# A change to a kernel

A Trainium2 kernel in raw Bass. Each change is traced through the code before it is run; then its result is given, and at the end why.

## The inputs

From the reference program:

~~~python
D_MODEL = 1024
BATCH = 1
SEQ = 512
DEPTH = 1
N_BRANCH = 4
MIX = D_MODEL // 4
ML_HEADS = 4
ML_DH = MIX // ML_HEADS
ML_CHUNK = 64
GLA_HEADS = 4
GLA_DH = MIX // GLA_HEADS
GLA_RANK = 16
GLA_TAU = 16.0
GLA_CHUNK = 16
CONF_WIDTH = 31
SC_WIDTH = 3
FFN_WIDTH = 3
FFN_HIDDEN = ((8 * D_MODEL // 3 + 255) // 256) * 256
EPS = 1e-6
IN_SPLITS = (
    ("ml_q", MIX), ("ml_k", MIX), ("ml_v", MIX), ("ml_o", MIX),
    ("ml_i", ML_HEADS), ("ml_f", ML_HEADS),
    ("gla_q", MIX), ("gla_k", MIX), ("gla_v", MIX), ("gla_r", MIX), ("gla_a", GLA_RANK),
    ("conf", 2 * MIX),
    ("sc", 3 * MIX),
    ("gate", N_BRANCH * D_MODEL),
)
IN_WIDTH = sum(w for _, w in IN_SPLITS)
POOL_WIDTH = D_MODEL // 2
POOL_GROUPS = 4
POOL_GROUP_DIM = POOL_WIDTH // POOL_GROUPS
POOL_WINDOWS = (2, 4, 8, 16)
N_HEADS = 8
HEAD_DIM = 64
ATTN_WIDTH = N_HEADS * HEAD_DIM
ROT_DIM = HEAD_DIM // 4
ROPE_THETA = 500000.0
IDX_HEADS = 8
IDX_DIM = 64
TOPK_MAX = 256
Q_BLOCK = 128
def setup_inputs(seed=0):
    out = dict(first_inputs(seed))
    for name, value in second_inputs(seed + 1).items():
        if name != "x":
            out[name + "_2"] = value
    return out
def setup_inputs(seed=0):
    import zlib
    import numpy as np
    out = dict(_drawn_inputs(seed))
    spreads = {}
    factors = {'tm_post_g': 3.066,
     'cm_post_g': 3.112,
     'ml_i_bias': 64.0,
     'ml_norm_g': 7.443,
     'gla_a_bias': 6.866,
     'gla_norm_g': 6.089,
     'conf_dw_b': 8.0,
     'conf_ln_g': 6.412,
     'conf_ln_b': 34.152,
     'conf_out_b': 25.09,
     'merge_gate_b': 8.0,
     'conv_b_2': 4.422,
     'norm_mix_g_2': 2.955,
     'norm_ffn_g_2': 3.384}
    for name, (base, spread) in spreads.items():
        noise = np.random.default_rng([zlib.crc32(name.encode()), seed]).standard_normal(out[name].shape)
        drawn = base * np.exp(spread * noise) if base else spread * noise
        out[name] = __import__('jax').numpy.asarray(drawn.astype(out[name].dtype))
    for name, factor in factors.items():
        out[name] = (out[name] * factor).astype(out[name].dtype)
    return out
~~~

## The kernel

This version passes the check below. Parts that the changes do not touch are left out, as marked.

~~~python
import numpy as np
import concourse.bass as bass
from concourse import mybir
from contextlib import ExitStack
FP32 = mybir.dt.float32
F32R = mybir.dt.float32r
U32 = mybir.dt.uint32
ALU = mybir.AluOpType
ACT = mybir.ActivationFunctionType
AX = mybir.AxisListType
P = 128
D = 1024
S = 512
KT = D // P
TT = S // P
MIX = D // 4
MT = MIX // P
HD = 64
MH = MIX // HD
GC = 16
NC = S // GC
CPT = P // GC
CONF_W = 31
FF = 2816
FT = FF // P
EPS = 1e-6
NEG = -1.0e30
TAKEN = -3.0e38
TOPK = S // 4
NH2 = 8
# ... lines 31 to 36 stand in the diff
IKW = HD + NH2
VECTORS = [
    [("c", 8), ("ada_b", 48), ("tm_pre_g", 8), ("tm_post_g", 8), ("cm_pre_g", 8), ("cm_post_g", 8), ("conf_out_b", 8)],
# ... lines 40 to 46 left out
COLUMN = {}
# ... lines 48 to 55 left out
CONST_AT = {}
# ... lines 57 to 62 left out
def shape_constants():
    out = np.zeros((P, N_CONST + 2 * S), np.float32)
    def put(name, a):
        at, n = CONST_AT[name]
# ... lines 67 to 98 left out
        self.bank, self.n, self.full = bank, n, None
# ... lines 100 to 102 left out
        self.turn = {}
        self.order = []
    def take(self, banks, times=1):
        k = self.turn.get(banks, 0)
        self.turn[banks] = k + 1
        b = banks[k % len(banks)]
        self.used[b] += 1
        t = Tile(b, self.used[b])
        self.used[b] += times - 1
        self.order.append((t, times))
        return t
# ... lines 114 to 119 left out
GEMM, AUX, HOLD = (0, 1, 2, 3), (4, 5, 6), (7,)
GATE_OF = {"y3": "gate3", "y2": "gate2", "y0": "gate0", "y1": "gate1", "yp": "gp", "ya": "ga"}
ORDER = {0: tuple(range(8)), 1: tuple(range(8)), 2: (7, 0, 1, 2, 3, 4, 5, 6), 3: tuple(range(8))}
def program(nc, A, out):
    ctx = ExitStack()
    with ctx:
# ... lines 126 to 128 left out
        def sem(name):
            if name not in sems:
                sems[name] = ctx.enter_context(nc.semaphore(name))
            return sems[name]
# ... lines 133 to 136 left out
        h_hi = sb("h_hi", [P, KT, S], F32R)
        h_lo = sb("h_lo", [P, KT, S], F32R)
        y_hi = sb("y_hi", [P, 4, S], F32R)
        y_lo = sb("y_lo", [P, 4, S], F32R)
# ... lines 141 to 144 left out
        sq = sb("sq", [P, 2, S])
        rstd = sb("rstd", [P, S])
        tbuf = sb("tbuf", [P, 2, S])
        small = sb("small", [P, 256])
# ... lines 149 to 152 left out
        bank = [ctx.enter_context(nc.psum_tensor(f"bank{b}", [P, 512], FP32)) for b in range(8)]
        def area(at, *shape):
            n = int(np.prod(shape))
            assert at + n <= WORK, (at, n)
            v = work[:, at:at + n]
            if len(shape) == 2:
                v = v.rearrange("p (a b) -> p a b", a=shape[0])
            if len(shape) == 3:
                v = v.rearrange("p (a b c) -> p a b c", a=shape[0], b=shape[1])
            return v
        def const(name):
            at, n = CONST_AT[name]
            return cst[:, at:at + n]
        def col(name, i=0, n=1):
            at = COLUMN[name]
            return par[:, at + i:at + i + n]
        ident = const("ident")
# ... lines 170 to 173 left out
        cf_u, cf_s, cf_acc = area(4096, MT, 30 + S), area(5184, MT, S), area(6208, MT, S)
        R = 2 * KT * S
# ... lines 176 to 196 left out
                r += n
        ADA_LOADED = {(0, 0): (8, 9), (0, 1): (10, 11), (0, 2): (12, 13), (0, 4): (14, 15),
                      (1, 0): (16, 17), (1, 1): (18, 19), (1, 2): (20, 21), (1, 3): (22, 23)}
# ... lines 200 to 208 stand in the diff
        gl_sq, gl_at, gl_o = area(R + 8192, S), area(R + 8704, TT, P), area(R + 9216, S)
        gl_a = small[:, 128:128 + MT * NC]
        gl_kdt = sq
        hid, cbuf, ybuf = area(0, FT, S), area(FT * S, 2, 2, S), area(FT * S + 4 * S, KT, S)
        pool_t, pooled = area(0, 3, 16 + S), area(1584, POOL_G, S)
        iq, ik = area(4096, 4, S), area(6144, S)
        at_q, at_k, at_v = area(R, 4, S), area(R + 2048, 4, S), area(R + 4096, TT, S)
        masks = [area(R + 6144 + P * (qt * (qt + 1) // 2), (qt + 1) * P) for qt in range(TT)]
        at_s, at_pt, pool_w = area(R + 7424, 2, S), area(R + 8448, 2, S), area(R + 7424, POOL_G, P)
        o_tok, gain_final = area(0, TT, D), area(FT * S + 4 * S, D)
        c_act, ml_gt, ml_mt, ml_d, ml_ms = small[:, 0:8], small[:, 48:64], small[:, 64:80], small[:, 96:100], small[:, 100:116]
        one = small[:, 249:250]
        iw_t, at_m, at_sum = small[:, 16:48], small[:, 192:208], small[:, 208:224]
        fin_s, eps = small[:, 224:236], small[:, 255:256]
        loaded = [sem("w_loaded0"), sem("w_loaded1")]
        hi_done = sem("w_hi_done")
        parted = [sem("w_parted0"), sem("w_parted1")]
        w_used = sem("w_used")
        full = [sem(f"bank_full{b}") for b in range(8)]
        read = [sem(f"bank_read{b}") for b in range(8)]
        def wait_full(eng, t, i=0):
            s, n, step = t.full
            eng.wait_ge(s, n + i * step)
        def wait_read(eng, t, i=0):
            eng.wait_ge(read[t.bank], t.n + i)
        def wait_free(pe, t, i=0):
            if t.n > 1:
                pe.wait_ge(read[t.bank], t.n - 1 + i)
        def done(ins, t):
            ins.then_inc(t.full[0], 1)
        def release(ins, t):
            ins.then_inc(read[t.bank], 1)
        class Chain:
            def __init__(self, eng, name):
                self.eng, self.sem, self.n = eng, sem(name), 0
            def tick(self, ins):
                ins.then_inc(self.sem, 1)
                self.n += 1
                return self.n
            def link(self, ins):
                self.eng.wait_ge(self.sem, self.tick(ins))
        U, unit = {}, 0
# ... lines 251 to 255 left out
            U[name] = unit
            unit += n
        N_UNITS = unit
# ... lines 259 to 266 stand in the diff
            qt = (n - NH2 - 3) // NH2
            return qt if n >= NH2 + 3 and (n - NH2 - 3) % NH2 == 0 else None
        def ga_step(n):
            return n // 2 if n < 16 and n % 2 else None
        tiles, T = Tiles(), {}
        def take(name, banks, n=1, times=1):
            T.setdefault(name, []).extend(tiles.take(banks, times) for _ in range(n))
# ... lines 274 to 277 left out
        take("ss0", HOLD)
        take("vec", AUX, len(VECTORS) - 1)
        take("ada0", AUX)
# ... lines 281 to 301 stand in the diff
        take("gl_u", AUX)
        take("gl_ms", AUX)
        take("gl_u", AUX, TT - 1)
# ... lines 305 to 344 left out
        for name, per, step in [(n, 2, 1) for n in ("sc", "conf", "ml", "gla", "gate0", "gate1", "gate2", "gate3", "wo", "pool", "q", "k",
                                                    "v", "iq", "gp", "ga", "wo2")] + \
# ... lines 347 to 437 left out
        def _(pool):
# ... lines 439 to 441 left out
            pool.dma_start(gl_low[:, S:S + MIX], A["gla_w_a2"][0]).then_inc(sem("bias_in"), 16)
# ... lines 443 to 447 left out
            pool.memset(cf_u[:, :, 0:30], 0.0).then_inc(sem("pads"), 1)
            def lo(u):
# ... lines 450 to 461 stand in the diff
                    wait_full(pool, T["gl_u"][n - 1])
                for hh in range(2):
                    h = 2 * t + hh
# ... lines 465 to 470 left out
            def hidden(n):
                pool.nop().then_inc(sem("hid" + n), 1)
# ... lines 473 to 486 left out
            for n in range(13):
# ... lines 488 to 495 left out
                pool.tensor_tensor(tbuf[:, n % 2, :], tbuf[:, n % 2, :], const("rope_cos"), ALU.mult).then_inc(sem("rope_kept"), 1)
# ... lines 497 to 502 left out
        def _(act):
            ch = Chain(act, "act_step")
            vector_load(act, 0)
            def split(u, i=0, units=0):
                act.wait_ge(loaded[u % 2], loaded_at(u) + (i * 16 if units else 0))
                if u >= 2:
                    act.wait_ge(w_used, u - 1 + i)
                act.activation(w_hi[u % 2][:, :], raw[u % 2][:, :], ACT.Copy).then_inc(hi_done, 1)
# ... lines 511 to 524 left out
            def rsqrt(t):
                wait_full(act, t)
                ch.link(act.activation(rstd[:, :], bank[t.bank][:, :], ACT.Ln, bias=eps))
                act.activation(rstd[:, :], rstd[:, :], ACT.Exp, scale=-0.5).then_inc(read[t.bank], 1)
            hn = [0]
            def norm_hi(shift=None):
                for c in range(KT):
# ... lines 532 to 534 left out
                    act.activation(h_hi[:, c, :], tbuf[:, c % 2, :], ACT.Identity, bias=b).then_inc(sem("h_hi"), 1)
            def y_split(src, k, n):
                act.wait_ge(sem("y_src"), n)
                act.activation(y_hi[:, k, :], src, ACT.Copy).then_inc(sem("y_hi"), 1)
# ... lines 539 to 544 left out
            def gate_step(name, c, bias, u, used):
                split(u + 1)
                for k in range(2):
                    cc = 2 * c + k
                    if used is not None:
                        wait_read(act, T[used][cc])
                    out_of(T[name][cc], gates[:, cc, :], ACT.Sigmoid, **({} if bias is None else {"bias": col("merge_gate_b", bias + cc)}))
            wait_read(act, T["vec"][0])
            act.activation(c_act, col("c", 0, KT), ACT.Silu).then_inc(sem("c_act"), 1)
            log_and_exp()
            for c in range(KT):
# ... lines 556 to 558 left out
                act.nop().then_inc(read[T["xT"][c].bank], 1)
# ... lines 560 to 587 left out
            for k, (dst, func, scale) in enumerate(((ml_q, ACT.Copy, HEAD_SCALE), (ml_k, ACT.Copy, 1.0), (None, None, None),
                                                    (ml_o, ACT.Sigmoid, 1.0))):
                split(u + k + 1)
                if dst is not None:
# ... lines 592 to 600 stand in the diff
                for cc in range(KT):
                    wait_read(act, T[name][cc])
# ... lines 603 to 623 stand in the diff
                act.activation(y_hi[:, 2 + c, :], cf_acc[:, c, :], ACT.Copy).then_inc(sem("y_hi"), 1)
            log_and_exp()
# ... lines 626 to 642 stand in the diff
                ch.link(act.activation(gl_e[:, c, :], bank[t.bank][:, :], ACT.Abs, bias=col("gla_a_bias", c)))
# ... lines 644 to 649 stand in the diff
            for c in range(MT):
                act.wait_ge(sem("gl_bs"), c + 1)
# ... lines 652 to 661 left out
                act.activation(gl_a[:, c * NC:(c + 1) * NC], gl_bs[:, c, GC - 1::GC], ACT.Exp, scale=TAU).then_inc(sem("gl_exp"), 1)
# ... lines 663 to 665 left out
            def gate2(tiles):
                for cc in tiles:
                    if cc % 2 == 0:
                        split(U["gate2"] + cc // 2 + 1)
                    wait_read(act, T["y3"][cc])
                    raw_gate("gate2", cc, 2 * KT)
            def gla_squares(c):
                t = T["gl_o"][c]
                wait_full(act, t)
                if c:
                    act.wait_ge(sem("y_src"), 4 + c)
# ... lines 677 to 689 left out
            act.wait_ge(w_used, U["y2"] + 1)
            for k in range(2):
                y_split(gl_k[:, k, :], 2 + k, 5 + k)
            def ada_more(b, c):
                for n in ADA_LOADED.get((b, c), ()):
                    if n == 8:
                        act.wait_ge(sem("y_lo"), 8)
# ... lines 697 to 705 left out
            def merged_hi(n):
                for c in range(KT):
                    act.wait_ge(sem("added"), KT * n + c + 1)
                    act.activation(h_hi[:, c, :], merged[:, c, :], ACT.Copy).then_inc(sem("h_hi"), 1)
# ... lines 710 to 872 left out
            for n in range(2 * TT):
                t = T["fin"][n]
                wait_full(act, t)
                act.activation(h_hi[:, n, :], bank[t.bank][:, :], ACT.Square, accum_out=fin_s[:, n:n + 1]).then_inc(sem("fin_sq"), 1)
# ... lines 877 to 879 left out
            act.activation(r, r, ACT.Exp, scale=-0.5).then_inc(sem("fin_rstd"), 1)
        @block.tensor
        def _(pe):
            def weights_ready(u, i=0):
                pe.wait_ge(parted[u % 2], u // 2 + 1 + i)
            def three(dst, u, at, n, hi, lo, first, last):
                s = u % 2
                pe.matmul(dst, w_hi[s][:, at:at + n], hi, start=first, stop=False)
                pe.matmul(dst, w_hi[s][:, at:at + n], lo, start=False, stop=False)
                return pe.matmul(dst, w_lo[s][:, at:at + n], hi, start=False, stop=last)
# ... lines 890 to 894 left out
            def ada_columns(t, n, first):
# ... lines 896 to 898 left out
                if alone:
                    pe.wait_ge(sem(f"ada_in{n}"), 16)
                    pe.wait_ge(sem("c_act"), 1)
                else:
                    pe.wait_ge(sem("ada_summed"), summed(n))
                for k in range(2):
                    at = 2 * (n - first) + k
                    for r in range(KT if alone else 1):
                        mm = pe.matmul(bank[t.bank][:, at:at + 1], ada_place(n)[:, r, k * P:(k + 1) * P],
                                       c_act[:, r:r + 1] if alone else one, start=r == 0, stop=r == KT - 1 or not alone)
                mm.then_inc(sem("ada_turned"), 1)
            hseen = [0]
            def column_unit(u, tl, kt=KT, hi=h_hi, lo=h_lo, j=0, rows=P, fresh=False, at=0):
                weights_ready(u, j)
                C = UNIT // kt
                for n, t in enumerate(tl):
                    wait_free(pe, t, j)
                    for k in range(kt):
                        if fresh and n == 0:
                            pe.wait_ge(sem("h_ready"), hseen[0] + k + 1)
                        mm = three(bank[t.bank][0:rows, :], u, k * C + (at + n) * P, rows, hi[:, k, :], lo[:, k, :], k == 0, k == kt - 1)
                    done(mm, t)
                if fresh:
# ... lines 922 to 927 stand in the diff
                    wait_free(pe, t)
                    for m in range(2):
                        for k in range(KT):
                            tok = slice((2 * n + m) * P, (2 * n + m + 1) * P)
                            mm = three_v(bank[t.bank][:, m * 256:(m + 1) * 256], u, k * 256, 256, h_hi[:, k, tok], h_lo[:, k, tok],
                                         k == 0, k == KT - 1)
                    done(mm, t)
            def turn(t, parts):
                wait_free(pe, t)
                for at, src in parts:
                    r, n = src.shape[0], src.shape[1]
                    mm = pe.transpose(bank[t.bank][0:n, at:at + r], src, ident[0:r, 0:r])
                done(mm, t)
            sn = [0]
            def mean_square(t, banks=None, cs=range(KT)):
                if cs[0] == 0:
                    wait_free(pe, t)
                for c in cs:
# ... lines 946 to 951 left out
                    mm = pe.matmul(bank[t.bank][:, :], const("ones_d"), sq[:, n % 2, :], start=c == 0, stop=c == KT - 1)
                    mm.then_inc(sem("sq_used"), 1)
# ... lines 954 to 979 left out
            def conformer_mean(t, src, there):
                wait_free(pe, t)
                for c in range(MT):
                    pe.wait_ge(there, c + 1)
                    mm = pe.matmul(bank[t.bank][:, :], const("ones_mix"), src[:, c, :], start=c == 0, stop=c == MT - 1)
                done(mm, t)
# ... lines 986 to 999 stand in the diff
            def ml_values(h):
# ... lines 1001 to 1030 stand in the diff
            branch_unit("y3", 0, 2)
            for c in range(MT):
                t = T["gl_z"][c]
                wait_free(pe, t)
# ... lines 1035 to 1040 stand in the diff
            column_unit(U["gla"] + 3, T["gla"][6:8])
            def gla_states(n):
                c, j = divmod(n, TT)
# ... lines 1044 to 1046 left out
                for hh in range(2):
                    mm = pe.matmul(bank[t.bank][hh * HD:(hh + 1) * HD, :], gl_kdt[:, c, j * P + hh * HD:j * P + (hh + 1) * HD],
# ... lines 1049 to 1051 left out
                    column_tile("gate2", GATE2_AFTER[n])
            def gla_scores(n):
                c, hh = divmod(n, 2)
                rows, t = slice(hh * HD, (hh + 1) * HD), T["gl_a"][n]
                wait_free(pe, t)
                pe.wait_ge(sem("gl_ks"), c + 1)
                for j in range(TT):
                    mm = pe.matmul(bank[t.bank][:, j * P:(j + 1) * P], gl_k[rows, c, j * P:(j + 1) * P],
                                   gl_q[rows, c, j * P:(j + 1) * P], start=True, stop=True)
                done(mm, t)
            def gla_within(n):
                c, hh = divmod(n, 2)
                rows, o = slice(hh * HD, (hh + 1) * HD), T["gl_o"][c]
                wait_read(pe, T["gl_a"][n])
                for j in range(TT):
# ... lines 1067 to 1089 stand in the diff
                wait_free(pe, t)
                done(pe.matmul(bank[t.bank][:, :], const("ones_head"), gl_sq, start=True, stop=True), t)
            for c in range(MT):
# ... lines 1093 to 1120 left out
            def ffn(n):
# ... lines 1122 to 1127 left out
                def down_unit(d, i=0, first=False, last=False):
# ... lines 1129 to 1141 left out
                    if not last:
                        mm.then_inc(w_used, 1)
# ... lines 1144 to 1205 left out
            pe.wait_ge(sem("y_lo"), 8 + POOL_G)
# ... lines 1207 to 1241 left out
            pe.wait_ge(sem("y_lo"), 8 + POOL_G + TT)
# ... lines 1243 to 1252 left out
        def _(dve):
            ch = Chain(dve, "dve_step")
            def lo(u, i=0):
                dve.wait_ge(hi_done, u + 1 + i)
                dve.tensor_tensor(w_lo[u % 2][:, :], raw[u % 2][:, :], w_hi[u % 2][:, :].bitcast(FP32), ALU.subtract)\
                   .then_inc(parted[u % 2], 1)
# ... lines 1259 to 1270 left out
                        dve.wait_ge(sem("h_hi"), hn[0])
# ... lines 1272 to 1275 left out
            def y_lo_of(src, k, n):
                dve.wait_ge(sem("y_hi"), n)
                dve.tensor_tensor(y_lo[:, k, :], src, y_hi[:, k, :].bitcast(FP32), ALU.subtract).then_inc(sem("y_lo"), 1)
# ... lines 1279 to 1283 left out
            dve.wait_ge(sem("c_act"), 1)
            def ada_sum(n, unit):
# ... lines 1286 to 1292 left out
                ins.then_inc(sem("ada_summed"), 1)
# ... lines 1294 to 1327 left out
            for c in range(2):
                wait_read(dve, T["sc"][4 + c])
                dve.nop().then_inc(sem("y_src"), 1)
# ... lines 1331 to 1340 left out
            def conf_taps(a, b):
                for tap in range(a, b):
                    for c in range(2):
                        dve.wait_ge(ch.sem, ch.n - 1)
# ... lines 1345 to 1352 stand in the diff
            ch.tick(dve.memset(r(5), 1.0))
            ch.link(dve.tensor_scalar(r(3), r(1), 0.0, None, ALU.min))
            ch.link(dve.tensor_tensor(r(3), r(3), r(2), ALU.subtract))
            ch.link(dve.tensor_tensor_scan(r(1), r(5), r(3), 0.0, ALU.mult, ALU.add))
            ch.link(dve.tensor_tensor(r(4), r(0), r(1), ALU.subtract))
            ch.link(dve.tensor_tensor_scan(nm, r(4), r(4), 0.0, ALU.max, ALU.max))
# ... lines 1359 to 1369 stand in the diff
                for m in range(2):
# ... lines 1371 to 1435 stand in the diff
            def add(t, c):
                wait_read(dve, t)
                gn[0] += 1
                dve.tensor_tensor(merged[:, c, :], merged[:, c, :], product(c), ALU.add).then_inc(sem("added"), 1)
            def gated(name, bias=None, first=False):
                for c in range(KT):
# ... lines 1442 to 1450 left out
                    ins = dve.scalar_tensor_tensor(out=dst, in0=bank[t.bank][:, :], scalar=0.0 if bias is None else col(bias, c),
                                                   in1=gates[:, c, :], op0=ALU.add, op1=ALU.mult)
                    release(ins, t)
                    if not first and c:
                        add(T[name][c - 1], c - 1)
# ... lines 1456 to 1463 stand in the diff
                release(dve.tensor_scalar(gl_bs[:, c, :], bank[t.bank][:, :], col("gla_a_bias", c), 0.0, ALU.add, ALU.min), t)
                wait_read(dve, t)
                ch.link(dve.tensor_tensor(gl_bs[:, c, :], gl_bs[:, c, :], gl_e[:, c, :], ALU.subtract))
                ch.link(dve.tensor_tensor_scan(gl_bs[:, c, :], const("chunk_reset"), gl_bs[:, c, :], 0.0, ALU.mult, ALU.add))
# ... lines 1468 to 1473 stand in the diff
            for c in range(MT):
                dve.wait_ge(sem("gl_exp"), c + 1)
                ch.tick(dve.tensor_tensor(gl_q[:, c, :], gl_q[:, c, :], gl_e[:, 0, :], ALU.mult))
                dve.tensor_tensor(gl_kd[:, c, :], gl_kd[:, c, :], gl_k[:, c, :], ALU.mult).then_inc(sem("gl_kd"), 1)
                ins = dve.tensor_tensor(gl_k[:, c, :], gl_k[:, c, :], gl_e[:, 1, :], ALU.mult)
                ins.then_inc(sem("gl_ks"), 1)
                dve.wait_ge(sem("gl_ks"), c + 1)
                dve.nop().then_inc(sem("gl_scaled"), 1)
# ... lines 1482 to 1491 left out
            dve.memset(gl_a[:, NC:NC + 1], 0.0).then_inc(sem("gl_zero"), 1)
            dve.wait_ge(sem("gl_zero"), 2)
            def gla_norm(c):
# ... lines 1495 to 1497 left out
                dve.tensor_tensor(gl_k[:, c, :], gl_o, gl_r[:, c, :], ALU.mult).then_inc(sem("y_src"), 1)
            for c in range(MT):
                if c:
                    wait_full(dve, T["gl_o"][c - 1])
# ... lines 1502 to 1509 left out
                for j in range(TT):
                    wait_read(dve, T["gl_u"][c * TT + j])
# ... lines 1512 to 1539 left out
                    dve.wait_ge(sem("h_hi"), hn[0])
# ... lines 1541 to 1627 left out
                ins.then_inc(sem("y_lo"), 1)
                dve.wait_ge(sem("y_lo"), 8 + g + 1)
# ... lines 1630 to 1715 left out
                                  ALU.subtract).then_inc(sem("y_lo"), 1)
                dve.wait_ge(sem("y_lo"), 8 + POOL_G + qt + 1)
# ... lines 1718 to 1775 left out
~~~

## The check

Each version is built for the chip and then run in the instruction-level simulator with its race detector on. The run must end, and the outputs must be finite and agree with the reference within bounds. A version can fail by a data race, a semaphore race, a deadlock, NaN or inf, wrong values, a read of memory that it has not written, or a refusal by the build. The simulator fills memory that was never written with NaN and refuses most reads of bytes that still belong to an earlier tile.

## Change 1, to the kernel above

~~~diff
--- before.py
+++ after.py
@@ -31,6 +31,7 @@
 POOL_G = 4
 UNIT = 2048
 HEAD_SCALE = 0.125
+VW = HD + 2
 C_ML, C_MLIF, C_GLA, C_GLAA = 0, 1024, 1032, 2056
 C_CONF, C_SC, C_GATE = 2072, 2584, 3352
 C_POOL, C_Q, C_K, C_V, C_IQ, C_IK, C_GATE2 = 0, 512, 1024, 1536, 2048, 2560, 2632
@@ -200,9 +201,10 @@
         ADA_TURNED = {(0, 2): (8, 9), (0, 3): (10, 11), (0, 4): (12, 13),
                       (1, 1): (14, 15), (1, 2): (16, 17), (1, 3): (18, 19), (1, 4): (20, 21)}
         ml_q, ml_k, ml_o = area(R, MT, S), area(R + 1024, MT, S), area(R + 2048, MT, S)
-        ml_v = area(R + 3072, TT, MH * (HD + 1))
-        ml_p, ml_h, ml_nm = area(R + 4112, 2, TT, S), area(R + 8208, TT, MIX), area(R + 9232, S)
-        ml_rows = area(R + 4112, 6, S)
+        ml_v = area(R + 3072, TT, MH * VW)
+        ml_p, ml_h, ml_nm = area(R + 4128, 2, TT, S), area(R + 8224, TT, MIX), area(7232, S)
+        ml_rows = area(R + 4128, 6, S)
+        ml_masked = sq
         gl_q, gl_k, gl_r, gl_v = area(R, MT, S), area(R + 1024, MT, S), area(R + 2048, MT, S), area(R + 3072, TT, MIX)
         gl_bs, gl_e, gl_kd = area(R + 4096, MT, S), area(R + 5120, 2, S), area(R + 6144, MT, S)
         gl_u, gl_ab = area(R + 4096, HD, NC), area(R + 6144, HD, NC)
@@ -259,8 +261,8 @@
         IFA = U["ifa"]
         def loaded_at(u):
             return 32 * (u // 2 + 1) + (16 if u >= IFA and (u - IFA) % 2 == 0 else 0)
-        CF_VAR_AT = 4
-        GATE3_AFTER = {1: 0, 3: 1, 5: 2, 7: 3, 9: 4, 13: 5}
+        CF_MEAN_AT, CF_VAR_AT, VALUES_AT = 3, 5, 4
+        ML_STEPS = [(2 * pair, j) for pair in range(MH // 2) for j in range(TT)]
         GATE2_AFTER = {0: 0, 1: 1, 2: 2, 3: 3, 5: 5, 6: 6}
         HEADS = TT * NH2
         def out_step(n):
@@ -281,21 +283,21 @@
         for name, n in (("sc", 6), ("conf", 4), ("ifa", 1), ("ml", 8)):
             take(name, GEMM, n)
         take("ml_cols", AUX)
-        take("cf_mu", AUX)
-        for h in range(MH):
-            for j in range(TT):
-                if h * TT + j == CF_VAR_AT:
-                    take("cf_var", AUX + HOLD)
-                take("ml_d", AUX + HOLD)
-                take("ml_qk", AUX + HOLD)
-                if h and j == 1:
-                    take("ml_n", AUX + HOLD)
-        take("ml_n", AUX + HOLD)
-        take("ml_hT", AUX, MT)
-        take("gate3", GEMM, 8)
+        take("ml_d", GEMM[3:] + HOLD, MH)
+        for step in range(len(ML_STEPS)):
+            if step == CF_MEAN_AT:
+                take("cf_mu", AUX)
+            if step == CF_VAR_AT:
+                take("cf_var", AUX)
+            take("ml_qk", AUX, 2)
+            if step == VALUES_AT:
+                take("ml_n", AUX, 2)
+        take("ml_n", AUX, 2)
+        take("gate3", GEMM[:3], 8)
         take("y3", GEMM, 8)
         take("gla", GEMM, 8)
         take("gl_z", AUX, MT)
+        take("ml_hT", AUX, MT)
         take("gl_kdT", AUX, MT)
         take("gl_u", AUX, TT)
         take("gl_a", AUX, 2)
@@ -450,12 +452,14 @@
                 pool.wait_ge(hi_done, u + 1)
                 pool.tensor_tensor(w_lo[u % 2][:, :], raw[u % 2][:, :], w_hi[u % 2][:, :].bitcast(FP32), ALU.subtract)\
                     .then_inc(parted[u % 2], 1)
-            for u in range(U["gate2"] + 1):
+            for u in range(IFA + 1):
+                lo(u)
+            for u in range(U["y3"] + 1, U["gate2"] + 1):
                 lo(u)
             for k in range(2):
                 wait_read(pool, T["gla"][4 + k])
-            wait_read(pool, T["ml_qk"][MH * TT - 1])
-            wait_read(pool, T["ml_qk"][MH * TT - 2])
+            for n in (2, 1):
+                wait_read(pool, T["ml_qk"][MH * TT - n])
             for n in range(MT * TT):
                 t, j = divmod(n, TT)
                 if n:
@@ -592,9 +596,6 @@
                     for c in range(2):
                         out_of(T["ml"][2 * k + c], dst[:, c, :], func, scale=scale)
             log_and_exp()
-            for c in range(2):
-                act.wait_ge(sem("cf_centered"), c + 1)
-                act.activation(cf_s[:, c, :], cf_acc[:, c, :], ACT.Square).then_inc(sem("cf_sq"), 1)
             def raw_gate(name, cc, bias=None):
                 out_of(T[name][cc], gates[:, cc, :], ACT.Identity, **({} if bias is None else {"bias": col("merge_gate_b", bias + cc)}))
             def open_gates(name):
@@ -603,21 +604,32 @@
                     act.activation(gates[:, cc, :], gates[:, cc, :], ACT.Sigmoid).then_inc(sem(f"{name}_open"), 1)
             act.wait_ge(sem("ml_cols"), 1)
             act.activation(ml_mt, ml_mt, ACT.Exp, scale=-1.0).then_inc(sem("ml_floor"), 1)
-            for n in range(MH * TT):
-                h, j = divmod(n, TT)
-                N = S - j * P
-                if n == CF_VAR_AT + 1:
-                    rsqrt(T["cf_var"][0])
-                wait_full(act, T["ml_d"][n])
+            def ml_decay(h, j, n):
+                g = ml_gt[:, j * MH + h:j * MH + h + 1]
                 if n >= 2:
                     wait_read(act, T["ml_qk"][n - 2])
-                release(act.activation(tbuf[:, n % 2, 0:N], bank[T["ml_d"][n].bank][:, 0:N], ACT.Exp,
-                                       bias=ml_gt[:, j * MH + h:j * MH + h + 1]), T["ml_d"][n])
-                if GATE3_AFTER.get(n, 1) % 2 == 0:
-                    split(U["gate3"] + GATE3_AFTER[n] // 2 + 1)
-                if n - 2 in GATE3_AFTER:
-                    raw_gate("gate3", GATE3_AFTER[n - 2], 3 * KT)
-            split(U["gate3"] + 4)
+                act.wait_ge(sem("ml_masked"), h + 1)
+                ins = act.activation(tbuf[:, n % 2, 0:P], ml_masked[:, h % 2, j * P:(j + 1) * P], ACT.Exp, bias=g)
+                if j < TT - 1:
+                    ins = act.activation(tbuf[:, n % 2, P:S - j * P], bank[T["ml_d"][h].bank][:, (j + 1) * P:S], ACT.Exp, bias=g)
+                ins.then_inc(sem("ml_exp"), 1)
+                if j == TT - 1:
+                    act.wait_ge(sem("ml_exp"), n + 1)
+                    act.nop().then_inc(read[T["ml_d"][h].bank], 1)
+            for step, (h, j) in enumerate(ML_STEPS):
+                for hh in range(2):
+                    ml_decay(h + hh, j, 2 * step + hh)
+                if step % 2 == 0:
+                    split(U["gate3"] + step // 2 + 1)
+                if step:
+                    raw_gate("gate3", step - 1, 3 * KT)
+                if step == CF_VAR_AT - 1:
+                    for c in range(2):
+                        act.wait_ge(sem("cf_centered"), c + 1)
+                        act.activation(cf_s[:, c, :], cf_acc[:, c, :], ACT.Square).then_inc(sem("cf_sq"), 1)
+                if step == CF_VAR_AT:
+                    rsqrt(T["cf_var"][0])
+            raw_gate("gate3", KT - 1, 3 * KT)
             for c in range(2):
                 act.wait_ge(sem("cf_scaled"), c + 1)
                 ch.link(act.activation(cf_acc[:, c, :], cf_acc[:, c, :], ACT.Silu, bias=col("conf_ln_b", c)))
@@ -626,17 +638,12 @@
             act.wait_ge(sem("ml_ms"), 1)
             ch.link(act.activation(ml_ms, ml_ms, ACT.Ln, scale=1.0 / HD, bias=eps))
             act.activation(ml_ms, ml_ms, ACT.Exp, scale=-0.5).then_inc(sem("ml_rs"), 1)
-            for cc in (6, 7):
-                raw_gate("gate3", cc, 3 * KT)
+            split(U["y3"] + 1)
             open_gates("gate3")
-            split(U["y3"] + 1)
-            act.wait_ge(w_used, U["y3"] + 1)
-            for k in range(2):
-                y_split(ml_q[:, k, :], k, 3 + k)
             u = U["gla"]
             split(u + 1)
             log_and_exp()
-            act.wait_ge(sem("y_lo"), 6)
+            wait_read(act, T["ml_n"][MH - 1])
             for c in range(MT):
                 t = T["gl_z"][c]
                 wait_full(act, t)
@@ -644,6 +651,9 @@
                 ch.link(act.activation(gl_e[:, c, :], gl_e[:, c, :], ACT.Exp, scale=-1.0))
                 act.activation(gl_e[:, c, :], gl_e[:, c, :], ACT.Ln, bias=1.0).then_inc(sem("gl_ln"), 1)
             split(u + 2)
+            for k in range(2):
+                y_split(ml_q[:, k, :], k, 3 + k)
+            act.wait_ge(sem("y_lo"), 6)
             for c in range(2):
                 out_of(T["gla"][c], gl_q[:, c, :], ACT.Copy, scale=HEAD_SCALE)
             TAU = 1.0 / 16.0
@@ -922,6 +932,15 @@
                     hseen[0] += kt
             def column_tile(name, n):
                 column_unit(U[name] + n // 2, [T[name][n]], at=n % 2)
+            def column_part(name, n, k0, k1):
+                u, t, at = U[name] + n // 2, T[name][n], n % 2
+                if k0 == 0:
+                    weights_ready(u)
+                    wait_free(pe, t)
+                for k in range(k0, k1):
+                    mm = three(bank[t.bank][:, :], u, k * 256 + at * P, P, h_hi[:, k, :], h_lo[:, k, :], k == 0, k == KT - 1)
+                if k1 == KT:
+                    done(mm, t)
             def token_unit(u, tl):
                 weights_ready(u)
                 for n, t in enumerate(tl):
@@ -986,14 +1005,12 @@
             pe.wait_ge(sem("ml_gates"), 1)
             turn(T["ml_cols"][0], [(r * 16 + j * MH, ml_rows[0:MH, 4 + r, j * P:(j + 1) * P]) for r in range(2) for j in range(TT)])
             column_unit(U["ml"] + 3, T["ml"][6:8])
-            conformer_mean(T["cf_mu"][0], cf_acc, sem("cf_conv"))
-            def ml_scores(h, j):
-                n = h * TT + j
-                t, N, lo = T["ml_d"][n], S - j * P, (h % 2) * HD
+            def ml_spread(h):
+                t = T["ml_d"][h]
                 wait_free(pe, t)
-                pe.matmul(bank[t.bank][:, 0:N], const("sel")[0:MH, h * P:(h + 1) * P], ml_nm[0:MH, j * P:S], start=True, stop=False)
-                done(pe.matmul(bank[t.bank][:, 0:P], ident, const("causal_st"), start=False, stop=True), t)
-                t = T["ml_qk"][n]
+                done(pe.matmul(bank[t.bank][:, :], const("sel")[0:MH, h * P:(h + 1) * P], ml_nm[0:MH, :], start=True, stop=True), t)
+            def ml_scores(h, j, n):
+                t, N, lo = T["ml_qk"][n], S - j * P, (h % 2) * HD
                 wait_free(pe, t)
                 done(pe.matmul(bank[t.bank][:, 0:N], ml_k[lo:lo + HD, h // 2, j * P:(j + 1) * P], ml_q[lo:lo + HD, h // 2, j * P:S],
                                start=True, stop=True), t)
@@ -1001,30 +1018,35 @@
                 t = T["ml_n"][h]
                 wait_free(pe, t)
                 for i in range(TT):
-                    wait_read(pe, T["ml_qk"][h * TT + i])
+                    wait_read(pe, T["ml_qk"][(h // 2) * 2 * TT + 2 * i + h % 2])
                     for j in range(i + 1):
-                        mm = pe.matmul(bank[t.bank][:, i * (HD + 1):(i + 1) * (HD + 1)], ml_p[:, h % 2, j, i * P:(i + 1) * P],
-                                       ml_v[:, j, h * (HD + 1):(h + 1) * (HD + 1)], start=j == 0, stop=j == i)
-                done(mm, t)
+                        mm = pe.matmul(bank[t.bank][:, i * VW:(i + 1) * VW], ml_p[:, h % 2, j, i * P:(i + 1) * P],
+                                       ml_v[:, j, h * VW:(h + 1) * VW], start=j == 0, stop=j == i)
+                mm.then_inc(sem("ml_valued"), 1)
+                done(pe.nop(), t)
             for c in range(2):
                 wait_read(pe, T["ml"][c])
                 wait_read(pe, T["ml"][2 + c])
                 wait_read(pe, T["ml"][4 + c])
-            for n in range(MH * TT):
-                h, j = divmod(n, TT)
-                if n == CF_VAR_AT:
+            for h in range(2):
+                ml_spread(h)
+            for step, (h, j) in enumerate(ML_STEPS):
+                if step == CF_MEAN_AT:
+                    conformer_mean(T["cf_mu"][0], cf_acc, sem("cf_conv"))
+                if step == CF_VAR_AT:
                     conformer_mean(T["cf_var"][0], cf_s, sem("cf_sq"))
-                ml_scores(h, j)
-                if h and j == 1:
-                    ml_values(h - 1)
-                if n in GATE3_AFTER:
-                    column_tile("gate3", GATE3_AFTER[n])
-            ml_values(MH - 1)
-            for cc in (6, 7):
-                column_tile("gate3", cc)
-            pe.wait_ge(sem("ml_normed"), 1)
-            for c in range(MT):
-                turn(T["ml_hT"][c], [(i * P, ml_h[:, i, c * P:(c + 1) * P]) for i in range(TT)])
+                for hh in range(2):
+                    ml_scores(h + hh, j, 2 * step + hh)
+                column_part("gate3", step, 0, 4)
+                if step == VALUES_AT - 1:
+                    for hh in range(2):
+                        ml_spread(2 + hh)
+                if step == VALUES_AT:
+                    for hh in range(2):
+                        ml_values(hh)
+                column_part("gate3", step, 4, KT)
+            for hh in range(2):
+                ml_values(2 + hh)
             def branch_unit(name, k0, n):
                 pe.wait_ge(sem("y_lo"), n)
                 column_unit(U[name], T[name], 2, y_hi[:, k0:k0 + 2, :], y_lo[:, k0:k0 + 2, :])
@@ -1035,6 +1057,10 @@
                 done(pe.matmul(bank[t.bank][:, :], gl_low[:, S + c * P:S + (c + 1) * P], gl_low[:, 0:S], start=True, stop=True), t)
             for k in range(3):
                 (token_unit if k == 2 else column_unit)(U["gla"] + k, T["gla"][2 * k:2 * k + 2])
+                if k == 0:
+                    pe.wait_ge(sem("ml_normed"), 1)
+                    for c in range(MT):
+                        turn(T["ml_hT"][c], [(i * P, ml_h[:, i, c * P:(c + 1) * P]) for i in range(TT)])
             for c in range(MT):
                 pe.wait_ge(sem("gl_kd"), c + 1)
                 turn(T["gl_kdT"][c], [(j * P, gl_kd[:, c, j * P:(j + 1) * P]) for j in range(TT)])
@@ -1067,23 +1093,24 @@
                     mm = pe.matmul(bank[o.bank][rows, j * P:(j + 1) * P], gl_v[:, j, n * HD:(n + 1) * HD], gl_at[:, j, :],
                                    start=j == 0, stop=False, skip_group_check=True)
                 mm.then_inc(sem("gl_at_used"), 1)
-            def gla_before(n):
-                c, hh = divmod(n, 2)
-                rows, o = slice(hh * HD, (hh + 1) * HD), T["gl_o"][c]
+            def gla_before(c):
+                o = T["gl_o"][c]
                 pe.wait_ge(sem("gl_state"), c + 1)
                 for k in range(1, NC):
-                    mm = pe.matmul(bank[o.bank][rows, k * GC:(k + 1) * GC], gl_u[rows, :, k - 1], gl_q[rows, c, k * GC:(k + 1) * GC],
-                                   start=False, stop=k == NC - 1, skip_group_check=True)
+                    for hh in range(2):
+                        rows = slice(hh * HD, (hh + 1) * HD)
+                        mm = pe.matmul(bank[o.bank][rows, k * GC:(k + 1) * GC], gl_u[rows, :, k - 1], gl_q[rows, c, k * GC:(k + 1) * GC],
+                                       start=False, stop=k == NC - 1, skip_group_check=True)
                 return mm
             def gla_result(c, tile):
                 gla_scores(2 * c)
-                column_tile("gate2", tile)
+                gla_scores(2 * c + 1)
+                column_part("gate2", tile, 0, 4)
                 wait_free(pe, T["gl_o"][c])
                 gla_within(2 * c)
-                gla_scores(2 * c + 1)
-                gla_before(2 * c)
+                column_part("gate2", tile, 4, KT)
                 gla_within(2 * c + 1)
-                done(gla_before(2 * c + 1), T["gl_o"][c])
+                done(gla_before(c), T["gl_o"][c])
             def gla_mean_square(c):
                 wait_read(pe, T["gl_o"][c])
                 t = T["gl_ms"][c]
@@ -1345,8 +1372,8 @@
                         ins = dve.scalar_tensor_tensor(out=cf_acc[:, c, :], in0=cf_u[:, c, tap:tap + S], scalar=col("conf_dw_w", tap * MT + c),
                                                        in1=cf_acc[:, c, :], op0=ALU.mult, op1=ALU.add)
                         ch.tick(ins)
-            TAPS_FIRST = 12
-            conf_taps(1, TAPS_FIRST)
+            lo(U["ml"])
+            conf_taps(1, 6)
             r = lambda k: ml_rows[0:MH, k, :]
             nm = ml_nm[0:MH, :]
             wait_read(dve, T["ifa"][0])
@@ -1359,11 +1386,13 @@
             ch.link(dve.tensor_tensor(r(5), r(1), nm, ALU.add))
             ch.link(dve.tensor_scalar(nm, nm, -1.0, None, ALU.mult))
             dve.nop().then_inc(sem("ml_gates"), 1)
-            conf_taps(TAPS_FIRST, CONF_W)
-            dve.wait_ge(ch.sem, ch.n)
-            for c in range(2):
-                dve.nop().then_inc(sem("cf_conv"), 1)
-            ch.tick(dve.memset(ml_v.rearrange("p j (h e) -> p (j h) e", h=MH)[:, :, HD:HD + 1], 1.0))
+            lo(U["ml"] + 1)
+            conf_taps(6, 11)
+            lo(U["ml"] + 2)
+            conf_taps(11, 16)
+            lo(U["ml"] + 3)
+            conf_taps(16, 20)
+            ch.tick(dve.memset(ml_v.rearrange("p j (h e) -> p (j h) e", h=MH)[:, :, HD:VW], 1.0))
             for c in range(2):
                 t = T["ml"][4 + c]
                 wait_full(dve, t)
@@ -1371,65 +1400,82 @@
                     ins = dve.tensor_copy(ml_v[:, 2 * c + m, :].rearrange("p (h e) -> p h e", h=MH)[:, :, 0:HD],
                                           bank[t.bank][:, m * 256:(m + 1) * 256].rearrange("p (h e) -> p h e", h=MH))
                 release(ins, t)
-            t = T["cf_mu"][0]
-            wait_full(dve, t)
-            for c in range(2):
-                ins = dve.tensor_tensor(cf_acc[:, c, :], cf_acc[:, c, :], bank[t.bank][:, :], ALU.subtract)
-                ins.then_inc(sem("cf_centered"), 1)
-            dve.wait_ge(sem("cf_centered"), 2)
-            dve.nop().then_inc(read[t.bank], 1)
+            lo(U["gate3"])
+            conf_taps(20, 25)
+            def conf_center():
+                t = T["cf_mu"][0]
+                wait_full(dve, t)
+                for c in range(2):
+                    ins = dve.tensor_tensor(cf_acc[:, c, :], cf_acc[:, c, :], bank[t.bank][:, :], ALU.subtract)
+                    ins.then_inc(sem("cf_centered"), 1)
+                dve.wait_ge(sem("cf_centered"), 2)
+                dve.nop().then_inc(read[t.bank], 1)
             t = T["ml_cols"][0]
             wait_full(dve, t)
             ins = dve.tensor_copy(small[:, 48:80], bank[t.bank][:, 0:32])
             ins.then_inc(sem("ml_cols"), 1)
             dve.wait_ge(sem("ml_cols"), 1)
             dve.nop().then_inc(read[t.bank], 1)
-            def ml_weights(h, j):
-                n, N = h * TT + j, S - j * P
-                wait_read(dve, T["ml_d"][n])
-                wait_full(dve, T["ml_qk"][n])
-                release(dve.tensor_tensor(ml_p[:, h % 2, j, j * P:S], bank[T["ml_qk"][n].bank][:, 0:N], tbuf[:, n % 2, 0:N], ALU.mult),
-                        T["ml_qk"][n])
+            def ml_mask(h):
+                t = T["ml_d"][h]
+                wait_full(dve, t)
+                if h >= 2:
+                    dve.wait_ge(sem("ml_exp"), 2 * TT - 1 + h % 2)
+                dve.tensor_tensor(ml_masked[:, h % 2, :].rearrange("p (j t) -> p j t", j=TT), bank[t.bank][:, :].rearrange("p (j t) -> p j t", j=TT),
+                                  const("causal_st").unsqueeze(1).broadcast_to([P, TT, P]), ALU.add).then_inc(sem("ml_masked"), 1)
+            def ml_weights(h, j, n):
+                t, N = T["ml_qk"][n], S - j * P
+                dve.wait_ge(sem("ml_exp"), n + 1)
+                wait_full(dve, t)
+                if h >= 2:
+                    dve.wait_ge(sem("ml_valued"), h - 1)
+                release(dve.tensor_tensor(ml_p[:, h % 2, j, j * P:S], bank[t.bank][:, 0:N], tbuf[:, n % 2, 0:N], ALU.mult), t)
             def ml_divide(h):
                 t = T["ml_n"][h]
                 wait_full(dve, t)
-                v = bank[t.bank][:, 0:TT * (HD + 1)].rearrange("p (i e) -> p i e", i=TT)
+                v = bank[t.bank][:, 0:TT * VW].rearrange("p (i e) -> p i e", i=TT)
                 ch.link(dve.tensor_scalar(ml_d, v[:, :, HD], -1.0, None, ALU.mult))
                 ch.link(dve.tensor_tensor(ml_d, v[:, :, HD], ml_d, ALU.max))
                 ch.link(dve.tensor_tensor(ml_d, ml_d, ml_mt[:, h:16:MH], ALU.max))
                 ch.link(dve.reciprocal(ml_d, ml_d))
                 release(dve.tensor_tensor(ml_h[:, :, h * HD:(h + 1) * HD], v[:, :, 0:HD], ml_d.unsqueeze(2).broadcast_to([P, TT, HD]),
                                           ALU.mult), t)
+            for h in range(2):
+                ml_mask(h)
             dve.wait_ge(sem("ml_floor"), 1)
-            for h in range(MH):
-                for j in range(TT):
-                    ml_weights(h, j)
-                    if h * TT + j == CF_VAR_AT + 1:
-                        wait_read(dve, T["cf_var"][0])
-                        for c in range(2):
-                            dve.scalar_tensor_tensor(out=cf_acc[:, c, :], in0=cf_acc[:, c, :], scalar=col("conf_ln_g", c), in1=rstd[:, :],
-                                                     op0=ALU.mult, op1=ALU.mult).then_inc(sem("cf_scaled"), 1)
-                    if h and j == 1:
-                        ml_divide(h - 1)
-            ml_divide(MH - 1)
+            for step, (h, j) in enumerate(ML_STEPS):
+                for hh in range(2):
+                    ml_weights(h + hh, j, 2 * step + hh)
+                if step % 2 == 0:
+                    lo(U["gate3"] + step // 2 + 1)
+                if step < CF_MEAN_AT:
+                    conf_taps(25 + 2 * step, 27 + 2 * step)
+                if step == CF_MEAN_AT - 1:
+                    dve.wait_ge(ch.sem, ch.n)
+                    for c in range(2):
+                        dve.nop().then_inc(sem("cf_conv"), 1)
+                if step == CF_MEAN_AT:
+                    conf_center()
+                    for hh in range(2):
+                        ml_mask(2 + hh)
+                if step == VALUES_AT + 1:
+                    for hh in range(2):
+                        ml_divide(hh)
+                if step == CF_VAR_AT + 1:
+                    wait_read(dve, T["cf_var"][0])
+                    for c in range(2):
+                        dve.scalar_tensor_tensor(out=cf_acc[:, c, :], in0=cf_acc[:, c, :], scalar=col("conf_ln_g", c), in1=rstd[:, :],
+                                                 op0=ALU.mult, op1=ALU.mult).then_inc(sem("cf_scaled"), 1)
+            for hh in range(2):
+                ml_divide(2 + hh)
             for h in range(MH):
                 wait_read(dve, T["ml_n"][h])
             hv = ml_h[:, :, :].rearrange("p i (h e) -> p (i h) e", h=MH)
             h2 = ml_p[:, 0, 0:2, :].rearrange("p a (b e) -> p (a b) e", e=HD)
             ch.link(dve.tensor_tensor(h2, hv, hv, ALU.mult))
             dve.tensor_reduce(ml_ms, h2, AX.X, ALU.add).then_inc(sem("ml_ms"), 1)
-            dve.wait_ge(sem("ml_rs"), 1)
-            dve.tensor_tensor(hv, hv, ml_ms.unsqueeze(2).broadcast_to([P, TT * MH, HD]), ALU.mult).then_inc(sem("ml_normed"), 1)
             for k in range(2):
                 y_lo_of(cf_acc[:, k, :], 2 + k, 3 + k)
-            for c in range(MT):
-                t = T["ml_hT"][c]
-                wait_full(dve, t)
-                wait_read(dve, T["ml"][6 + c])
-                release(dve.scalar_tensor_tensor(out=ml_q[:, c, :], in0=bank[t.bank][:, :], scalar=col("ml_norm_g", c), in1=ml_o[:, c, :],
-                                                 op0=ALU.mult, op1=ALU.mult), t)
-                wait_read(dve, t)
-                dve.nop().then_inc(sem("y_src"), 1)
             gn = [0]
             def product(c):
                 return rstd[:, :] if c % 3 == 2 else tbuf[:, c % 3, :]
@@ -1456,8 +1502,8 @@
                 if not first:
                     add(T[name][KT - 1], KT - 1)
             gated("y3", first=True)
-            for k in range(2):
-                y_lo_of(ml_q[:, k, :], k, 5 + k)
+            dve.wait_ge(sem("ml_rs"), 1)
+            dve.tensor_tensor(hv, hv, ml_ms.unsqueeze(2).broadcast_to([P, TT * MH, HD]), ALU.mult).then_inc(sem("ml_normed"), 1)
             for c in range(MT):
                 t = T["gl_z"][c]
                 dve.wait_ge(sem("gl_ln"), c + 1)
@@ -1468,6 +1514,16 @@
                 b = gl_bs[:, c, :].rearrange("p (n k) -> p n k", k=GC)
                 dve.tensor_tensor(gl_kd[:, c, :].rearrange("p (n k) -> p n k", k=GC), b[:, :, GC - 1:GC].broadcast_to([P, NC, GC]), b,
                                   ALU.subtract).then_inc(sem("gl_bs"), 1)
+            for c in range(MT):
+                t = T["ml_hT"][c]
+                wait_full(dve, t)
+                wait_read(dve, T["ml"][6 + c])
+                release(dve.scalar_tensor_tensor(out=ml_q[:, c, :], in0=bank[t.bank][:, :], scalar=col("ml_norm_g", c), in1=ml_o[:, c, :],
+                                                 op0=ALU.mult, op1=ALU.mult), t)
+                wait_read(dve, t)
+                dve.nop().then_inc(sem("y_src"), 1)
+            for k in range(2):
+                y_lo_of(ml_q[:, k, :], k, 5 + k)
             for c in range(2):
                 for k in (0, 2):
                     wait_read(dve, T["gla"][k + c])
~~~

### Trace

1. Hunks in order.
- `VW = HD + 2` = 66. `ml_v` becomes 4 x 264 words at R+3072. `ml_p`/`ml_rows` move to R+4128, `ml_h` to R+8224, `ml_nm` to 7232. `ml_masked` aliases `sq`.
- Step constants: `CF_MEAN_AT, CF_VAR_AT, VALUES_AT = 3, 5, 4`, and `ML_STEPS`.
- Tile takes: `ml_d` on banks (3, 7), `gate3` on (0, 1, 2), `cf_mu`, `cf_var`, `ml_qk` and `ml_n` all on `AUX`; `ml_hT` after `gl_z`.
- Pool: `lo` skips units IFA+1 to y3.
- Scalar queue: `ml_decay`, semaphores `ml_masked` and `ml_exp`, moved `split`, `raw_gate` and `y_split`.
- Tensor queue: `column_part`, `ml_spread`, `ml_scores`, `ml_values` with `ml_valued` and a nop, moved turns, merged `gla_before`.
- Vector queue: `lo` for the skipped units, spread taps, `ml_mask`, `ml_weights`, moved `ml_divide`, moved normalisation.

2. Areas. `ml_v` ends at R+3072+1056 = R+4128, `ml_p` at R+8224, `ml_h` at R+9248. The old `ml_nm` ended at R+9744, so nothing grows. `ml_nm` at 7232 starts where `cf_acc` ends (6208+1024) and ends at 7744, below R = 8192. `h2` spans R+4128 to R+5152 and now meets `gl_e` at R+5120. Can the scalar queue write `gl_e` while `h2` is being reduced? It first passes `act.wait_ge(sem("ml_ms"), 1)`, raised by that reduction. Closed.

3. Weight residues. The vector queue runs `lo` for ml to ml+3, gate3, then at steps 0, 2, 4, 6 gate3+1 to gate3+4. By the two-tiles-per-unit counts, gate3+4 is y3, so with Pool's two ranges every unit up to gate2 is covered once. Do two engines raising `parted` confuse a wait? `lo(u)` waits `hi_done` u+1, and `split(u)` waits `w_used` u-1, so unit u-2 was already consumed. Closed.

4. The removed `act.wait_ge(w_used, U["y3"] + 1)` protected `y_hi[:, 0:2]`. `y_split` now follows `split(u + 2)` with u = U["gla"], which waits `w_used` at gla+1. That is stronger. Closed.

5. `ml_d`. Heads 0 to 3 take banks 3, 7, 3, 7. `ml_spread(2)` in the tensor queue's step 3 waits for head 0's release, which the scalar queue gives after n = 6. That needs `ml_qk[4]` read, which the vector queue does in its step 2. `ml_mask(2)` waits `ml_exp` at 2*4-1 = 7, reached by n = 6; head 3 waits 8, reached by n = 7. No cycle here.

6. `AUX` rotation. `take` picks `banks[k % len(banks)]` with one counter per tuple, and `AUX` is (4, 5, 6). With `ml_cols` at relative index 0, the loop gives:
- steps 0 to 2: `ml_qk[0..5]` at 1 to 6;
- step 3: `cf_mu` at 7, `ml_qk[6]`, `[7]` at 8, 9;
- step 4: `ml_qk[8]`, `[9]` at 10, 11, then `ml_n[0]`, `[1]` at 12, 13;
- step 5: `cf_var` at 14, `ml_qk[10]`, `[11]` at 15, 16.
Each tile shares its bank with the tile three indices before it. The tensor queue's writing order matches these takes.

7. Step 4 by hand. `ml_n[0]` (12) needs index 9, `ml_qk[7]`, read; the vector queue reads it in its step 3. `ml_n[1]` (13) needs index 10, `ml_qk[8]`, read. That read is `ml_weights(2, 0, 8)`, which waits `ml_valued` at h-1 = 1. Could this block? `ml_values(0)` comes first and its last matmul raises `ml_valued` to 1, so `ml_qk[8]` is released and `ml_values(1)` goes on, raising it to 2 for `ml_weights(3, 0, 9)`. Step 4 completes on all queues.

8. Step 5 on the tensor queue. `cf_var` (14) needs index 11, `ml_qk[9]`, read: satisfied. It also needs `cf_sq`, which the scalar queue raises at its step 4 after `cf_centered`: available. Then `ml_scores(2, 1, 10)` runs `wait_free(pe, t)` for `ml_qk[10]` at index 15, which is the bank of index 12, `ml_n[0]`. `wait_free` asks `read[t.bank] >= t.n - 1`, so every earlier tile of that bank, `ml_n[0]` included, must have been released.

9. Who releases `ml_n[0]`? Only the last instruction of `ml_divide(0)`, `release(dve.tensor_tensor(ml_h...), t)`. The vector loop places it under `if step == VALUES_AT + 1`, so in step 5, and that loop body begins with `ml_weights(h + hh, j, 2 * step + hh)`. At step 5 this is `ml_weights(2, 1, 10)`, which runs `wait_full(dve, t)` on `ml_qk[10]`.

10. The cycle: the vector queue waits for `ml_qk[10]` to be full before reaching `ml_divide(0)`; the tensor queue waits for `ml_divide(0)` before it writes `ml_qk[10]`. Could something else free the bank? The scalar queue releases `ml_d` and, through `rsqrt`, `cf_var` (index 14, another bank), never `ml_n`. Could the divide overtake? The Trainium skill states that the VectorE queue is strict FIFO, and raw waits stand in program order. Could the earlier version's rotation excuse this? It used four banks and other indices, so it says nothing here. The cycle holds on every schedule.

11. Remaining places. In `ml_values`, `mm.then_inc(sem("ml_valued"), 1)` is followed by `done(pe.nop(), t)` with no wait between. The Trainium skill's PSUM page says a trailing nop is not a completion signal. For heads 0 and 1 the vector queue has already waited `ml_valued` at 2 in step 4. For heads 2 and 3 nothing printed orders `ml_divide` behind the matmul, a possible race, but it lies after step 5 and is never reached.

12. Later code: `column_part` splits one accumulation group around others in different banks. `gla_before` now follows both `gla_within` calls; the two heads write different quadrants, so one head's start does not clear the other's bits. `gl_a[1]` is filled earlier, and the `gl_at` handshake on `gl_at_used` has no printed cycle.

13. Ranking. The certain fault is the bank cycle between `ml_qk[10]` and `ml_n[0]` at step 5. It is met before the possible race on `ml_n[2]` and `ml_n[3]`. The forecast is that the tensor and vector queues wait on each other for ever.

Verdict before the run: it deadlocks (chance of passing: 3 in 100).

### Result

The version deadlocked.

~~~text
DeadlockException: Deadlock detected!
simulate(): machine quiescent with 18 timeline(s) still parked — deadlock:
  Core 0: ACT waits for DVE, DVE waits for PE, PE waits for ACT.
  The program has branches, so an instruction said to be still to come may never run.
  Core 0: ACT is stuck at I-919 (EventSemaphore, just before kernel.py:612): bank_read4 (Sem118) is 9 and must be >= 11. DVE I-8352 (TensorTensor, kernel.py:1432) would add 1, but comes 1 instruction after I-8351, where DVE is stuck; 50 more instructions would add to it.
  Core 0: DVE is stuck at I-8351 (EventSemaphore, just before kernel.py:1432): bank_full4 (Sem110) is 10 and must be >= 11. PE I-3153 (Matmult, kernel.py:1015) would add 1, but PE is stuck at it; 49 
~~~

## Trying a fix

Steps 8 to 10 found it: bank_full4 at 10 and bank_read4 at 9 are `ml_n[0]`, full but unread, so `ml_qk[10]` never makes 11; ACT's 612 follows. The divide must precede step 5's `ml_weights`. Step 11's unguarded nop in `ml_values` is mended too. The message is cut.

~~~diff
--- before.py
+++ after.py
@@ -1024,4 +1024,5 @@
                                        ml_v[:, j, h * VW:(h + 1) * VW], start=j == 0, stop=j == i)
                 mm.then_inc(sem("ml_valued"), 1)
+                pe.wait_ge(sem("ml_valued"), h + 1)
                 done(pe.nop(), t)
             for c in range(2):
@@ -1459,5 +1460,5 @@
                     for hh in range(2):
                         ml_mask(2 + hh)
-                if step == VALUES_AT + 1:
+                if step == VALUES_AT:
                     for hh in range(2):
                         ml_divide(hh)
~~~

At the end of step 4 both divides need only `ml_values(0)` and `ml_values(1)`, whose inputs the vector queue has already supplied, so `ml_qk[10]` and `ml_qk[11]` find their banks released. The added wait counts one matmul increment per head, already issued, and orders the divides of heads 2 and 3. The remaining risk is a hidden fault in the moved normalisation or the merged `gla_before`, whose surroundings are partly left out; the printed orders there agree. Chance of passing: 82 in 100.

The patched version failed with a data race.

~~~text
RaceCondition: Single-core race (core 0)
WRITE(small) without proper synchronization with prior op READ(small) which is DVE instruction #191, but this WRITE is only synchronized with DVE instructions through #190.
Prior Instruction I-8362 : DVE TensorTensor wait:S[dve_step]>=124 out=[dt.float32@work_set+16416:[[17936, 128], [256, 4], [1, 64]]] in=[dt.float32@bank4_set:[[512, 128], [66, 4], [1, 64]], dt.float32@small_set+96:[[256, 128], [1, 4], [0, 64]]] op=AluOpType.mult  update:S[bank_read4]++1
[cut]
~~~

### A second try, on top of the first

The deadlock is gone and a race that it hid now shows. The prior instruction I-8362 multiplies bank 4 by `small` from column 96, which is `ml_d`, and raises bank_read4: it is the last line of `ml_divide(0)`. The WRITE of `small` is likely the first line of `ml_divide(1)`, which reuses `ml_d`; the message is cut before naming it. That write is ordered only through DVE #190, while the read is #191. Each `ch.link` waits for its own step, but `release` adds no wait. Change 1 set this off by placing `ml_divide(hh)` in pairs, where scores and waits stood between before. A repair can wait for the release before `ml_d` is rewritten; put inside `ml_divide`, it also covers heads 2 and 3, the same slip.

~~~diff
--- before.py
+++ after.py
@@ -1442,4 +1442,5 @@
                 release(dve.tensor_tensor(ml_h[:, :, h * HD:(h + 1) * HD], v[:, :, 0:HD], ml_d.unsqueeze(2).broadcast_to([P, TT, HD]),
                                           ALU.mult), t)
+                wait_read(dve, t)
             for h in range(2):
                 ml_mask(h)
~~~

`wait_read(dve, t)` counts the increment that the multiply itself raises, so it cannot block, and it orders every later write of `ml_d` behind that read. The next release of the same bank comes after this wait in the vector queue, and the tensor queue writes each later tile of the bank only behind `wait_free`, so the count stays unambiguous. The printed reuse of `ml_p`, `tbuf` and `rstd` is ordered by other semaphores. What remains is a fault hidden in the later gated linear attention code, partly left out. Chance of passing: 82 in 100.

The patched version passed the check.

The run confirms that with `wait_read(dve, t)` in `ml_divide` the race on `ml_d` is gone; the patched version was not run on a chip. The two tries together cure both faults: the first moves the divides ahead of the wait that blocked them, and the second orders the reuse of `ml_d`. After head 3 the wait repeats one in the later loop over `T["ml_n"]`. A wait between the paired divides would do as well. No run tested the guard before the nop alone.

## Why change 1 failed

The rule comes from the code: a queue runs its waits in program order, and a bank frees only by its reader's increment. The Trainium skill calls the VectorE queue strict FIFO, so a chip would hang too (not run).

Before the change, `AUX + HOLD` gave four banks. The next take on the bank of `ml_n` for head h-1 was `ml_qk` of step (h, 3), and `ml_divide(h - 1)` stood between `ml_weights(h, 1)` and `ml_weights(h, 2)`, ahead of the wait for that tile.

The second rule concerns scratch. A buffer that one divide reads last may be rewritten only behind a wait or an explicit drain that covers that read. Before, the vector queue waited for `ml_qk` of (h, 3) to be full between two divides, and the tensor queue writes that tile only after the earlier divide's release. Back to back, the paired calls lost that indirect order.

The summary's "PE waits for ACT" differs from the code, where DVE owes the read that the matmul needs; likely the simulator named a later ACT increment.

The trace in hindsight. The forecast of a deadlock was right. Steps 8 to 10 decided it, and the first try's run reached the divides once they came earlier.

The trace missed the second fault: it listed the remaining places in step 11 without the reuse of `ml_d` by two divides in a row. The deadlock hid it, since the vector queue never reached `ml_divide(0)`.

Step 2 is false in "now meets": the old `h2` ended at R+4112+1024 = R+5136, already past R+5120. Its closing wait still holds.

Step 3 rested on the order of units in `U`, which is left out. Step 12 passed over the `gl_at` handshake with lines missing; the patched version passed with that code unchanged.

Step 11's trailing nop is a possible race that the first run never reached. The first try put a wait before it, so no run shows whether the check would have reported it.

To carry over. When tiles of different kinds are put on one shorter bank rotation, find for each take the earlier tile on its bank, and check that its reader's release stands, on that reader's queue, before any wait that depends on the new tile. When calls are moved next to each other, check also that a wait covers the first call's last read of any scratch that the second rewrites.
